# A change to a kernel

A Trainium2 kernel in raw Bass. Each change is traced through the code before it is run; then its result is given, and at the end why.

## The inputs

From the reference program:

~~~python
D_MODEL = 1024
BATCH = 1
SEQ = 128
DEPTH = 2
DEC_BATCH = 1
DEC_SEQ = 512
PAST_LEN = 256
GRID_W = 64
GLA_HEADS = 4
GLA_DV = D_MODEL // 8
GLA_DK = GLA_DV // 2
GLA_RANK = 16
GLA_TAU = 16.0
GLA_CHUNK = 32
GMLP_CHUNK = 128
GMLP_CH = 128
GMLP_GROUPS = (D_MODEL // 2) // GMLP_CH
ATTN_HEADS = 8
ATTN_KV_HEADS = 2
ATTN_HEAD_DIM = 64
ATTN_GROUP = ATTN_HEADS // ATTN_KV_HEADS
WINDOW = 128
ATTN_BLOCK = 128
ROPE_BASE = 10000.0
BRANCH_W = D_MODEL // 2
N_BRANCH = 3
N_GROUPS = 4
EXPERTS_PER_GROUP = 4
N_EXPERTS = N_GROUPS * EXPERTS_PER_GROUP
TOP_K_IN_GROUP = 2
EXPERT_FF = D_MODEL // 4
LN_EPS = 1e-5
IN_WIDTHS = (GLA_HEADS * GLA_DK, GLA_HEADS * GLA_DK, GLA_HEADS * GLA_DV, GLA_HEADS * GLA_DV,
             GLA_RANK, GLA_RANK, 2 * GMLP_GROUPS * GMLP_CH,
             ATTN_HEADS * ATTN_HEAD_DIM, ATTN_KV_HEADS * ATTN_HEAD_DIM, ATTN_KV_HEADS * ATTN_HEAD_DIM,
             N_BRANCH * D_MODEL)
IN_COLS = sum(IN_WIDTHS)
F32 = jnp.float32
~~~

The reference program's inputs, by name, type and shape:

~~~text
x_prompt: float32 [1, 128, 1024]
x_sample: float32 [1, 512, 1024]
state_gla: float32 [1, 2, 2, 4, 64, 128]
cache_k: float32 [1, 2, 256, 2, 64]
cache_v: float32 [1, 2, 256, 2, 64]
c: float32 [1, 1024]
c_ctx: float32 [1024]
ada_w: float32 [2, 1024, 6144]
ada_b: float32 [2, 6144]
w_in: float32 [2, 1024, 6432]
gla_gate_w: float32 [2, 2, 16, 256]
gla_gate_b: float32 [2, 2, 256]
gla_norm_g: float32 [2, 512]
gmlp_ln_g: float32 [2, 512]
gmlp_ln_b: float32 [2, 512]
gmlp_ws: float32 [2, 4, 128, 128]
gmlp_bs: float32 [2, 4, 128]
attn_sink: float32 [2, 8]
w_branch: float32 [2, 3, 512, 1024]
w_out: float32 [2, 1024, 1024]
ln1_g: float32 [2, 1024]
ln1_b: float32 [2, 1024]
ln2_g: float32 [2, 1024]
ln2_b: float32 [2, 1024]
router_group_w: float32 [2, 1024, 4]
router_group_b: float32 [2, 4]
router_expert_w: float32 [2, 1024, 16]
router_expert_b: float32 [2, 16]
expert_w_gate: float32 [2, 16, 1024, 256]
expert_w_up: float32 [2, 16, 1024, 256]
expert_w_down: float32 [2, 16, 256, 1024]
~~~

## The kernel

This version passes the check below. Parts that the changes do not touch are left out, as marked.

~~~python
from contextlib import ExitStack
import numpy as np
import concourse.bass as bass
from concourse import mybir
F32, I32, BF16 = mybir.dt.float32, mybir.dt.int32, mybir.dt.bfloat16
ALU, ACT, AXL = mybir.AluOpType, mybir.ActivationFunctionType, mybir.AxisListType
P = 128
D = 1024
KD = D // P
DEPTH = 2
T = 5
TOK = T * P
# ... lines 13 to 17 left out
GLA_TAU = 16.0
# ... lines 19 to 31 left out
MOD_FIRST, MOD_ALL = 8, 24
# ... lines 33 to 40 left out
    it = (T + 1) * p + t
    return names[it:it + 1] if it < 2 * T + 1 else names[it:]
def keys_beside(p, t):
    return range(KV_HEADS) if (p, t) == (1, 3) else ()
def rot_beside(u):
    return {0: (0, 1, 2), 2: (3, 4, 5)}.get(u, ())
def merge_step(m):
    run, q = divmod(m, 4)
    half, n = ((0, 1), (0, 0), (1, 1), (1, 0), (0, 2), (1, 2))[run]
    return half, n, q
def gates_beside(u):
    if u < 12:
        return u if u % 2 == 0 else None
    return {13: 12, 16: 14, 19: 16}.get(u)
def branches_beside(u):
    if u < 11:
# ... lines 57 to 64 stand in the diff
    local = [("new", m) for m in ([0] if n == 0 else range(max(1, n - 1), min(4, n + 1) + 1))]
    cached = [] if n == 0 else [("old", 0), ("old", 1)]
    return local + cached if n == 1 else cached + local
MERGE_STEPS = 24
GROUP = 32
STAGED = GROUP + 1
MOD_FROM = 4
def mod_beside(m):
    return MOD_FIRST + m - MOD_FROM if MOD_FROM <= m < MOD_FROM + MOD_ALL - MOD_FIRST else None
def mods_early(l, after):
    if l == DEPTH - 1:
        return ()
    return {("ak", 0): (0,), ("ak", 1): (1,), ("tok", 0): (2,), ("tok", 1): (3,), ("tok", 2): (4,), ("tok", 3): (5,), ("u", 1): (6, 7)}.get(after, ())
H_SUMMED = 4
def weights_summed(m, part):
    return H_SUMMED + m + part + 1
def kept_count(m, i):
    return 3 * (m // 2) + i + (2 if m >= 4 else 0)
def sum_count(l, b):
    return b + 1 if l < DEPTH - 1 else b - MOD_FIRST + 1
def by_scalar(t, h):
    return h == 0 or t < 3
def boundary_order():
    return [("sum", 2), ("hT", 0, 0), ("hT", 0, 1), ("sum", 3), ("hT", 1, 0), ("hT", 1, 1), ("sum", 4),
            ("hT", 2, 0), ("hT", 2, 1), ("hT", 3, 0), ("hT", 3, 1), ("hT", 4, 0), ("hT", 4, 1)]
def router_order(t):
    if t == 0:
        return []
    turned = [("h2T", t - 1, h) for h in range(2)]
    if t < T:
        return turned + ([("lg", t - 2)] if t >= 2 else [])
    return [("lg", T - 2)] + turned + [("lg", T - 1)]
def build_tables(l):
# ... lines 98 to 156 left out
    def gates(m):
        half, n, q = merge_step(m)
        block(("mg", half, n, q // 2), ("gate", half, n, q + 1))
        for i in (m, m + 1):
            if mod_beside(i) is not None:
                block(("ada", mod_beside(i)), ("mod", mod_beside(i)))
        block(("wb", half, n, q // 2), ("proj", half, n, q + 1))
        job("D", "gate", half, n, q)
        job("D", "gate", half, n, q + 1)
    def branch(m):
        job("D", "proj", *merge_step(m))
        if mod_beside(m) is not None:
            job("D", "mod", mod_beside(m))
    for u in range(UNITS // 2):
# ... lines 171 to 178 left out
        if gates_beside(u) is not None:
            gates(gates_beside(u))
        for m in branches_beside(u):
# ... lines 182 to 185 left out
    branch(MERGE_LATE)
    branch(MERGE_LATE + 1)
    for m in range(MERGE_LATE + 2, MERGE_STEPS, 2):
# ... lines 189 to 222 left out
    for j in range(NE + 3):
        block(("gate", j), ("gu", j))
# ... lines 225 to 281 left out
def build_program(nc, A):
    with ExitStack() as ctx:
# ... lines 284 to 291 left out
        mg = sb("mg", KD * TOK)
# ... lines 293 to 306 left out
        er = sb("er", 4 * 15)
# ... lines 308 to 315 left out
        mg3 = mg[:, :].rearrange("p (k t) -> p k t", k=KD)
# ... lines 317 to 346 left out
        QUARTER = 4 * HALF
# ... lines 348 to 352 left out
        ws1 = beside[:, QUARTER:QUARTER + 512].rearrange("p (k c) -> p k c", k=4)
        ht12 = [[quarter(mg[:, QUARTER * (2 + i):QUARTER * (3 + i)]) for i in range(2)],
# ... lines 355 to 380 left out
        yg = [[(mg, br)[w][:, D * t:D * (t + 1)] for w in range(2)] for t in range(T)]
        ysum = [ar[:, 5376 + D * i:5376 + D * (i + 1)] for i in range(2)]
        ys = ysum
        xgT = [mg[:, D * i:D * (i + 1)].rearrange("p (k s) -> p k s", k=KD) for i in range(2)]
        xg = [mg[:, 2048 + D * i:2048 + D * (i + 1)] for i in range(2)]
        silu, hid = mg[:, 4096:4352], mg[:, 4352:4608]
        hidT = [mg[:, 4608 + 256 * i:4864 + 256 * i].rearrange("p (f s) -> p f s", f=2) for i in range(2)]
# ... lines 388 to 395 left out
        class Layer:
            def __init__(self, l):
                def sem(name):
                    return ctx.enter_context(nc.semaphore(f"{name}_{l}"))
                self.jobs, self.number, self.moved, self.blocks, self.moe_block = TABLES[l]
                self.block_no = {name: n for n, (name, _) in enumerate(self.blocks)}
                self.filled, self.act_moved, self.dve_moved = sem("filled"), sem("act_moved"), sem("dve_moved")
                self.act_step, self.dve_step = sem("act_step"), sem("dve_step")
                if l:
                    self.first_scaled, self.out_stored = sem("first_scaled"), sem("out_stored")
                    self.std2_ready, self.x2_done = sem("std2_ready"), sem("x2_done")
                if l == DEPTH:
                    self.mean_ready = sem("mean_ready")
                    return
                if l:
                    self.rs_ready, self.x_norm, self.var2_ready = sem("rs_ready"), sem("x_norm"), sem("var2_ready")
                self.landed = [sem(f"landed{i}") for i in range(RING)]
                self.landed_beside = sem("landed_beside")
                self.summed, self.product, self.kept, self.gate_ready = (sem(n) for n in ("summed", "product", "kept", "gate_ready"))
                self.vectors_in, self.gates_in, self.mixer_in, self.router_in = (sem(n) for n in ("vectors_in", "gates_in", "mixer_in", "router_in"))
                self.acc_ready = sem("acc_ready")
                self.softplus, self.decay_ready, self.exp_ready, self.qk_ready = (
                    sem(n) for n in ("softplus", "decay_ready", "exp_ready", "qk_ready"))
                self.var_ready, self.std_ready, self.vn_ready = sem("var_ready"), sem("std_ready"), sem("vn_ready")
                self.rope_ready, self.states_in, self.square_ready, self.bra_ready = (
                    sem(n) for n in ("rope_ready", "states_in", "square_ready", "bra_ready"))
                self.exp_done, self.p_ready = sem("exp_done"), sem("p_ready")
                self.merged, self.brb_ready, self.x_back, self.ln_rows = sem("merged"), sem("brb_ready"), sem("x_back"), sem("ln_rows")
                self.x1_done, self.h2_ready, self.masks_ready, self.route_ready, self.scattered = (
                    sem(n) for n in ("x1_done", "h2_ready", "masks_ready", "route_ready", "scattered"))
                self.gexp_in, self.gexp = sem("gexp_in"), sem("gexp")
                self.silu_ready = sem("silu_ready")
                self.xg_in = [sem(f"xg_in{i}") for i in range(2)]
                self.y_stored = [sem(f"y_stored{i}") for i in range(2)]
                self.mod_staged, self.mod_rows_in = [sem(f"mod_staged{i}") for i in range(2)], sem("mod_rows_in")
                self.experts_done, self.h2_stored = sem("experts_done"), sem("h2_stored")
                self.kv_out, self.states_out = sem("kv_out"), sem("states_out")
                self.first_in = [sem(f"first_in{w}") for w in range(2)]
                self.yg_in = [sem(f"yg_in{t}") for t in range(1, T)]
            def slot(self, key):
                return PS[:, self.number[key] % 4, :]
            def wait_filled(self, eng, key, more=0):
                eng.wait_ge(self.filled, self.number[key] + 1 + more)
                return self.slot(key)
# ... lines 440 to 452 left out
            def moe_slot(self, s, part):
                return self.expert_in((3 * s + part) % HOME_PARTS)[0]
# ... lines 455 to 459 left out
            def wait_block(self, pe, name, more=0):
                n = self.block_no[name]
                if n >= self.moe_block:
                    n -= self.moe_block
                    landed, before = self.expert_in(n % HOME_PARTS)
                    pe.wait_ge(landed, 16 * (before + n // HOME_PARTS + 1) + more)
                    return None
                pe.wait_ge(self.landed[n % RING], 16 * (n // RING + 1) + more)
                return self.ring_slot(name)
# ... lines 469 to 510 left out
        chunk_home = [mg[:, 0:BLK], mg[:, BLK:2 * BLK], br[:, 0:BLK], br[:, BLK:2 * BLK], br[:, 2 * BLK:3 * BLK],
# ... lines 512 to 536 left out
        def start(block):
            @block.scalar
            def _(act):
# ... lines 540 to 553 left out
                for k in SCALAR_FEATURES:
                    nc.scalar.activation(h3[:, k, 0:P], h3[:, k, 0:P], ACT.Identity, scale=mod3[:, 8 + k, 1:2], bias=mod3[:, k, 1:2])
                    nc.scalar.activation(h3[:, k, P:TOK], h3[:, k, P:TOK], ACT.Identity, scale=mod3[:, 8 + k, 0:1], bias=mod3[:, k, 0:1])\
# ... lines 557 to 633 left out
        def first_rows_scaled(act, was, on):
            act.wait_ge(was.first_in[0], 16 * 3)
            nc.scalar.activation(ysum[0], yg[0][0], ACT.Copy, scale=R["w1"][:, 0:1]).then_inc(on.first_scaled, 1)
            act.wait_ge(was.yg_in[0], 16 * 2)
            nc.scalar.activation(ysum[1], yg[1][0], ACT.Copy, scale=R["w1"][:, 1:2]).then_inc(on.first_scaled, 1)
        def tile_normalised(act, on, t):
# ... lines 640 to 642 left out
            nc.scalar.activation(x3[:, t, :], x3[:, t, :], ACT.Identity, scale=st[:, 50 + t:51 + t], bias=st[:, 56 + t:57 + t])\
# ... lines 644 to 677 left out
        def finish(block, was, on):
# ... lines 679 to 691 left out
            def _(act):
                step = Steps(act, on.act_step)
                first_rows_scaled(act, was, on)
                for t in range(T):
                    act.wait_ge(on.mean_ready, t + 1)
                    step(nc.scalar.activation(squares, x3[:, t, :], ACT.Square, bias=st[:, 56 + t:57 + t], accum_out=st[:, 12 + t:13 + t]))
                    nc.scalar.activation(st[:, 40 + t:41 + t], st[:, 12 + t:13 + t], ACT.Sqrt, scale=1.0 / D, bias=eps).then_inc(on.std2_ready, 1)
            @block.vector
            def _(dve):
                step = Steps(dve, on.dve_step)
                V = nc.vector
                for t in range(T + 1):
                    if t < T:
                        x = x3[:, t, :]
                        out = experts_scaled(dve, step, was, on, t)
                        step(V.tensor_tensor_reduce(out=x, in0=x, in1=out, scale=1.0, scalar=0.0, op0=ALU.add, op1=ALU.add,
# ... lines 708 to 717 left out
        def layer(block, l, was, on):
            next_layer = l + 1
            def block_source(l, name):
                kind = name[0]
                if kind == "ada":
                    return A["ada_w"][next_layer if name[1] < MOD_FIRST else l, :, 256 * name[1]:256 * (name[1] + 1)].rearrange("(k p) c -> p k c", p=P)
# ... lines 724 to 728 left out
                if kind == "mg":
# ... lines 730 to 733 left out
            def _(sp):
# ... lines 735 to 750 left out
                def strip_load(e, s, part, home):
                    at = HOME * home + BLK * part
                    sp.dma_start(store[:, at:at + BLK],
                                 A[("expert_w_gate", "expert_w_up")[part]][l, e, :, :].rearrange("(p k) f -> p (k f)", p=P))\
                        .then_inc(on.moe_slot(s, part), 16)
# ... lines 756 to 762 left out
                for i in (0, 5, 1, 2, 3, 4):
                    e, part = divmod(i, 3)
                    on.wait_filled(sp, ("gate",) + merge_step(MERGE_STEPS - 1) if i == RING else on.blocks[on.moe_block + i - RING][1])
                    if part < 2:
                        strip_load(e, e, part, e)
                    else:
                        down_load(e, e, e)
                for e in range(2, NE):
# ... lines 771 to 773 left out
                    for part in range(2):
                        strip_load(e, e % 2, part, e % HOMES)
# ... lines 776 to 788 left out
                with sp.If(extra > 0):
                    e = sp.value_load(exi[0:1, NE:NE + 1], min_val=0, max_val=NE - 1)
                    on.wait_filled(sp, ("gu", NE - 2))
                    for part in range(2):
                        strip_load(e, 0, part, 0)
# ... lines 794 to 797 left out
                with sp.If(extra > 1):
                    pairs = sp.value_load(exi[0:1, TILES:TILES + 1], min_val=NE // 2, max_val=TILES // 2 - 1)
                    with sp.Fori(NE // 2, TILES // 2 - 1) as i:
                        with sp.If(i < pairs):
                            for j in (NE + 1, NE + 2):
# ... lines 803 to 805 left out
                                for part in range(2):
                                    strip_load(e, j % 2, part, j % 2)
# ... lines 808 to 828 left out
            def _(pool):
# ... lines 830 to 847 left out
                        pool.dma_start(pieces[:, at:at + half, :], cst("att_mask")[:, 0:2 * P].unsqueeze(1).to_broadcast([P, half, 2 * P]))\
                            .then_inc(zeroed, 16)
                else:
                    for t in range(T):
                        pool.wait_ge(on.x2_done, t + 1)
                        pool.dma_start(y_out[P * t:P * (t + 1), :], x3[:, t, :]).then_inc(on.out_stored, 16)
                for c in range(4):
                    on.wait_moved(pool, ("kv", c))
                    pool.dma_start(A["new_state"][l, c // 2, 2 * (c % 2):2 * (c % 2) + 2, :, :].rearrange("h k v -> (h k) v"),
                                   t1[:, c, 0, :]).then_inc(on.states_out, 16)
                on.wait_moved(pool, ("ckv", 0))
                pool.dma_start(A["new_k"][l, :, :], kvt[:, 0, 0:P]).then_inc(on.kv_out, 16)
                pool.dma_start(A["new_v"][l, :, :], kvt[:, 0, P:2 * P]).then_inc(on.kv_out, 16)
                pool.wait_ge(on.states_out, 16 * 4)
# ... lines 862 to 871 stand in the diff
                        pool.wait_ge(on.mod_staged[b % 2], 16 * (2 * ((b - MOD_FIRST) // 2) + 2))
                        bias_load(b + 2)
                for staged_rows in on.mod_staged:
                    pool.wait_ge(staged_rows, 16 * (MOD_ALL - MOD_FIRST))
                on.wait_filled(pool, ("pv", UNITS // 2 - 1))
                for v, (vector, cond) in enumerate(((0, 1), (0, 0), (2, 1), (2, 0), (1, 1), (1, 0))):
                    pool.dma_start(bcA[:, v, :] if v < 2 else bcB[:, v - 2, :], mod_rows[vector, cond, :].partition_broadcast(P))\
# ... lines 879 to 884 stand in the diff
                    pool.wait_ge(on.out_stored, 16 * T)
                pool.wait_ge(on.merged, KD)
                on.wait_moved(pool, ("mod", MOD_ALL - 1))
                pool.dma_start(x3, y_out.rearrange("(t p) d -> p t d", p=P)).then_inc(on.x_back, 16)
                pool.wait_ge(on.h2_stored, 16 * T)
                if l == 0:
                    pool.wait_ge(zeroed, 16 * 2)
                def listed_rows(s):
                    pool.indirect_dma_start(xg[s % 2], None, rows_h2, bass.IndirectOffsetOnAxis(ap=idxi[:, s:s + 1], axis=0))\
                        .then_inc(on.first_in[s % 2], 16)
                pool.wait_ge(on.route_ready, FIRST_LISTED)
                listed_rows(0)
                pool.wait_ge(on.route_ready, PLACES)
# ... lines 898 to 927 left out
            def _(pe):
# ... lines 929 to 979 left out
                def modulation(b, sums):
                    ps = on.wait_slot(pe, ("mod", b))
                    pe.wait_ge(on.acc_ready, sum_count(l, b))
                    if b < MOD_FIRST:
# ... lines 984 to 1010 left out
                for c in range(5):
                    if c < 4:
                        pe.wait_ge(on.qk_ready, c + 1)
# ... lines 1014 to 1139 left out
                    last.then_inc(on.filled, 1)
                def product(out, w, h, first, last_one):
                    for k in range(4):
                        last = mm(out, w[:, k, :], h[:, k, :], first and k == 0, last_one and k == 3)
                    return last
                def gates(m):
                    half, n, q = merge_step(m)
                    w = view(on.wait_block(pe, ("mg", half, n, q // 2)), KD)
                    pair = m // 2
                    turn1, turn2 = ht12[m // 8 > 0]
                    x = on.wait_slot(pe, ("gate", half, n, q))
                    left, right = x[:, 0:HALF], x[:, 512:512 + HALF]
                    product(left, w[:, 0:4, 0:P], h11, True, True).then_inc(on.product, 1)
                    product(right, w[:, 4:8, 0:P], h21, True, True).then_inc(on.product, 1)
                    y = on.wait_slot(pe, ("gate", half, n, q + 1))
                    low, high = y[:, 0:HALF], y[:, 512:512 + HALF]
                    pe.wait_ge(on.summed, weights_summed(m, 0))
                    if m == 8:
                        pe.wait_ge(on.kept, kept_count(4, 0))
                    product(low, ws1, turn1, True, True).then_inc(on.product, 1)
                    product(high, w[:, 4:8, P:2 * P], ht4, True, True)
                    pe.wait_ge(on.summed, weights_summed(m, 1))
                    pe.wait_ge(on.kept, kept_count(m, 1))
                    product(left, w[:, 0:4, 0:P], turn2, False, True).then_inc(on.product, 1)
                    pe.wait_ge(on.kept, kept_count(m, 2))
                    product(low, w[:, 4:8, 0:P], h22, False, True)
                    pe.wait_ge(on.kept, kept_count(m, 3))
                    product(left, w[:, 0:4, P:2 * P], h12, False, True).then_inc(on.filled, 2)
                def branch(m):
                    half, n, q = merge_step(m)
                    if n == 0:
                        pe.wait_ge(on.bra_ready, GLA_H)
                    elif n == 1:
                        pe.wait_ge(on.brb_ready, 4)
                    else:
                        on.wait_moved(pe, ("pv", UNITS // 2 - 1))
                    w = view(on.wait_block(pe, ("wb", half, n, q // 2))[:, 0:4 * 256], 4)
                    feature_major(("proj", half, n, q), w, br3, slice(P * (q % 2), P * (q % 2) + P), 4 * n)
                    if mod_beside(m) is not None:
                        modulation(mod_beside(m), acc)
                for u in range(UNITS // 2):
# ... lines 1181 to 1190 left out
                    if gates_beside(u) is not None:
                        gates(gates_beside(u))
                    for m in branches_beside(u):
# ... lines 1194 to 1201 left out
                branch(MERGE_LATE)
                branch(MERGE_LATE + 1)
                for m in range(MERGE_LATE + 2, MERGE_STEPS, 2):
# ... lines 1205 to 1258 left out
                def lanes_gate_up(s):
                    on.wait_moved(pe, ("xg", s))
                    on.wait_block(pe, ("gate", s))
# ... lines 1262 to 1290 left out
                def gate_up(j, n):
                    on.wait_moved(pe, ("xg", j), 4 * n)
                    on.wait_block(pe, ("gate", j), 16 * n)
# ... lines 1294 to 1372 left out
            def _(act):
                step = Steps(act, on.act_step)
                def f(out, in_, func, **kw):
                    return nc.scalar.activation(out, in_, func, **kw)
# ... lines 1377 to 1384 left out
                if l:
                    def features_moved(t):
                        c = 1 if t == 0 else 0
                        for h in range(2):
                            if by_scalar(t, h):
                                ps = on.wait_filled(act, ("hT", t, h))
                                for k in range(4 * h, 4 * h + 4):
                                    last = f(h3[:, k, P * t:P * (t + 1)], ps[:, P * (k - 4 * h):P * (k - 4 * h + 1)], ACT.Identity,
                                             scale=mod3[:, 8 + k, c:c + 1], bias=mod3[:, k, c:c + 1])
# ... lines 1394 to 1398 left out
                            features_moved(t - 1)
                    features_moved(T - 1)
                ps = on.wait_filled(act, ("lr",))
                f(lr[0:32, 0:HALF], ps[0:32, 0:HALF], ACT.Copy)
                moved(f(lr[64:96, 0:HALF], ps[64:96, 0:HALF], ACT.Copy))
                for c in range(2):
                    ps = on.wait_filled(act, ("aq", c))
                    moved(f(tok2(aqk[:, c, :]), ps2(ps), ACT.Copy, scale=DK ** -0.5))
                on.wait_moved(act, ("vec",))
                if l:
                    act.wait_ge(on.x2_done, T)
                for c in range(4):
                    ps = on.wait_filled(act, ("z", c))
                    if c:
                        act.wait_ge(on.qk_ready, c)
                    f(tok2(bufA), ps2(ps), ACT.Abs, bias=vec[:, V_GB + c:V_GB + c + 1]).then_inc(on.softplus, 1)
                    act.wait_ge(on.softplus, 2 * c + 1)
                    step(f(bufA, bufA, ACT.Exp, scale=-1.0))
                    f(bufA, bufA, ACT.Ln, bias=1.0).then_inc(on.softplus, 1)
                    name, dst = ("vtok", vtok) if c < 2 else ("av", av)
                    if l and c == 0:
                        act.wait_ge(on.out_stored, 16 * T)
                    for t in range(T):
                        ps = on.wait_filled(act, (name, c % 2, t))
                        moved(f(dst[:, t, 256 * (c % 2):256 * (c % 2 + 1)], ps[:, 0:256], ACT.Gelu_apprx_tanh if c < 2 else ACT.Copy))
                    act.wait_ge(on.decay_ready, c + 1)
                    f(bufA, bufB, ACT.Exp, scale=1.0 / GLA_TAU)
                    f(bufM, bufB, ACT.Exp, scale=-1.0 / GLA_TAU)
                    f(er[:, 15 * c:15 * c + 15], er[:, 15 * c:15 * c + 15], ACT.Exp, scale=1.0 / GLA_TAU).then_inc(on.exp_ready, 1)
                for c in range(4):
                    ps = on.wait_filled(act, ("ktok", c))
                    if c >= 2:
                        on.wait_filled(act, ("kv", c - 2))
                    moved(f(ktok[c % 2], ps[:, 0:TOK], ACT.Copy))
                    ps = on.wait_filled(act, ("u", c))
                    moved(f(tok2(br3[:, 4 + c, :]), ps2(ps), ACT.Gelu_apprx_tanh))
                    if c == 0:
                        act.wait_ge(on.var_ready, T)
                        f(st[:, 40:45], st[:, 12:22].rearrange("p (t v) -> p t v", v=2)[:, :, 1], ACT.Sqrt, bias=eps).then_inc(on.std_ready, 1)
                ps = on.wait_filled(act, ("wsT",))
                moved(f(wsT[:, :], ps[:, 0:512], ACT.Copy))
                ps = on.wait_filled(act, ("kcT",))
                moved(f(kcT.rearrange("p g t -> p (g t)"), ps[:, 0:512], ACT.Copy))
                for p in range(PAIRS):
                    for t in range(T + 1):
                        for name, c in late_projections(p, t):
# ... lines 1445 to 1454 left out
                def head_roots(heads):
                    for h in heads:
                        ps = on.wait_filled(act, ("ms", h))
                        step(f(tok2(sq[h % 2]), ps2(ps), ACT.Ln, scale=1.0 / DV, bias=eps))
                    for h in heads:
                        moved(f(sq[h % 2], sq[h % 2], ACT.Exp, scale=-0.5))
# ... lines 1461 to 1463 left out
                def gate_parts(m):
                    half, n, q = merge_step(m)
                    pair = m // 2
                    x, y = on.slot(("gate", half, n, q)), on.slot(("gate", half, n, q + 1))
                    act.wait_ge(on.product, 4 * pair + 1)
                    if m:
                        on.wait_moved(act, ("proj",) + merge_step(m - 1))
                    f(sig[0][:, 0:HALF], x[:, 0:HALF], ACT.Copy).then_inc(on.kept, 1)
                    act.wait_ge(on.product, 4 * pair + 3)
                    f(sig[1][:, HALF:TOK], y[:, 0:HALF], ACT.Copy).then_inc(on.kept, 1)
                    act.wait_ge(on.product, 4 * pair + 4)
                    f(sig[0][:, HALF:TOK], x[:, 0:HALF], ACT.Copy).then_inc(on.kept, 1)
                    on.wait_filled(act, ("gate", half, n, q + 1))
                    f(sig[1][:, 0:HALF], x[:, 0:HALF], ACT.Copy).then_inc(on.gate_ready, 1)
                def gates_opened(m):
                    act.wait_ge(on.gate_ready, 5 * (m // 2) + 3)
                    for i in range(2):
                        f(sig[i], sig[i], ACT.Sigmoid).then_inc(on.gate_ready, 1)
                for u in range(UNITS // 2):
                    for i in (2 * u, 2 * u + 1):
                        keys = keys_of(i // HEADS) + 1
                        on.wait_moved(act, ("s", i))
                        f(pbuf[i % 4][:, 0:keys], pbuf[i % 4][:, 0:keys], ACT.Exp, scale=-1.0, bias=sm[:, i % 4:i % 4 + 1],
# ... lines 1487 to 1491 left out
                    if u == 3:
                        act.wait_ge(on.bra_ready, GLA_H)
                        act.wait_ge(on.summed, H_SUMMED)
                    if 3 <= u < 5:
                        f(ht12[1][u - 3], ht12[0][u - 3], ACT.Copy).then_inc(on.kept, 1)
                    if gates_beside(u) is not None:
# ... lines 1498 to 1504 left out
                    if gates_beside(u) is not None:
                        gates_opened(gates_beside(u))
                for m in range(MERGE_LATE + 2, MERGE_STEPS, 2):
# ... lines 1508 to 1520 left out
                f(R["ge"], R["ge"], ACT.Exp).then_inc(on.gexp, 1)
                act.wait_ge(on.gexp_in, 2)
                f(R["dq"], R["dq"], ACT.Exp).then_inc(on.gexp, 1)
# ... lines 1524 to 1573 left out
            def _(dve):
# ... lines 1575 to 1580 left out
                def tt(out, a, b, op):
                    return V.tensor_tensor(out, a, b, op)
# ... lines 1583 to 1589 left out
                def normalise(x, t):
                    step(V.tensor_scalar(x, x, st[:, 12 + 2 * t:13 + 2 * t], st[:, 50 + t:51 + t], ALU.subtract, ALU.mult))
# ... lines 1592 to 1599 left out
                def modulation(b):
                    ps = on.wait_filled(dve, ("mod", b))
                    if b < MOD_FIRST:
                        moved(first_mod(b, ps))
                        return
                    dve.wait_ge(on.mod_staged[b % 2], 16 * (2 * ((b - MOD_FIRST) // 2) + 1))
# ... lines 1606 to 1630 left out
                    row_sums(step, on.wait_block(dve, ("ada", b)), sums[b % 2]).then_inc(on.acc_ready, 1)
                def early(after):
                    for b in mods_early(l, after):
                        modulation(b)
                if l < DEPTH - 1:
                    conditioned(0, first_acc)
                for c in range(2):
                    ps = on.wait_filled(dve, ("ak", c))
                    moved(V.tensor_copy(tok2(aqk[:, 2 + c, :]), ps2(ps)))
                    if l < DEPTH - 1 and c == 0:
                        conditioned(1, first_acc)
                    early(("ak", c))
                if l < DEPTH - 1:
                    conditioned(2, first_acc)
                for c in range(4):
                    d = c // 2
                    ps = on.wait_filled(dve, ("z", c))
                    dve.wait_ge(on.softplus, 2 * c + 1)
                    moved(V.tensor_scalar(tok2(bufM), ps2(ps), vec[:, V_GB + c:V_GB + c + 1], 0.0, ALU.add, ALU.min))
                    on.wait_moved(dve, ("z", c))
                    dve.wait_ge(on.softplus, 2 * c + 2)
                    step(tt(bufM, bufM, bufA, ALU.subtract))
                    if d == 0:
                        step(V.tensor_tensor_scan(bufB, cst("run"), bufM, 0.0, ALU.mult, ALU.add))
                    else:
                        step(V.tensor_tensor_scan(bufB[:, ::-1], cst("run"), bufM[:, ::-1], 0.0, ALU.mult, ALU.add))
                    B3 = bufB.rearrange("p (t s) -> p t s", t=T)
                    e3 = er[:, 15 * c:15 * c + 15].rearrange("p (a t) -> p a t", a=3)
                    end = P - 1 if d == 0 else 0
                    step(V.tensor_copy(e3[:, 0, :], B3[:, :, P // 2]))
                    step(V.tensor_copy(e3[:, 2, :], B3[:, :, end]))
                    step(tt(e3[:, 1, :], e3[:, 2, :], e3[:, 0, :], ALU.subtract))
                    tt(B3, B3, bc(e3[:, 0, :].unsqueeze(2), [P, T, P]), ALU.subtract).then_inc(on.decay_ready, 1)
                    if l < DEPTH - 1:
                        conditioned(3 + c, first_acc)
                    dve.wait_ge(on.exp_ready, c + 1)
                    tt(mg3[:, c, :], aqk[:, c % 2, :], bufA, ALU.mult)
                    tt(mg3[:, 4 + c, :], aqk[:, 2 + c % 2, :], bufM, ALU.mult).then_inc(on.qk_ready, 1)
                    early(("tok", c))
                if l < DEPTH - 1:
                    conditioned(7, first_acc)
                on.wait_moved(dve, ("vtok", 1, T - 1))
                for t in range(T):
                    stats(vtok[:, t, :], t, 512, on.var_ready, 0)
                dve.wait_ge(on.std_ready, 1)
                step(V.reciprocal(st[:, 50:55], st[:, 40:45]))
                ones_at = CONST["ones"][0]
                V.tensor_copy(counting[:, :], const[:, ones_at:ones_at + 2 * P])
                V.tensor_copy(ids[:, :], cst("ids"))
                for t in range(T):
                    normalise(vtok[:, t, :], t)
                dve.wait_ge(on.mixer_in, 16 * N_MIXER)
# ... lines 1683 to 1695 left out
                for c in range(4):
                    d = c // 2
                    e3 = er[:, 15 * c:15 * c + 15].rearrange("p (a t) -> p a t", a=3)
# ... lines 1699 to 1722 left out
                for p in range(PAIRS):
                    for t in range(T + 1):
# ... lines 1725 to 1732 left out
                            if name == "cq":
                                ps = on.wait_filled(dve, ("cq", c))
                                moved(V.tensor_copy(tok2(br3[:, 8 + c, :]), ps2(ps)))
                            elif name == "ckv":
                                ps = on.wait_filled(dve, ("ckv", c))
                                moved(V.tensor_copy(kvt[:, c, :], ps[:, 0:256]))
                        for g in keys_beside(p, t):
                            ps = on.wait_filled(dve, ("kT", g))
                            moved(V.tensor_copy(kT[:, g, :], ps[:, 0:TOK]))
                        if (p, t) == (PAIRS - 1, T - 1):
                            turn1, turn2 = ht12[0]
                            tt(turn1, h12, h11, ALU.subtract).then_inc(on.summed, 1)
                            dve.wait_ge(on.summed, 1)
# ... lines 1746 to 1758 stand in the diff
                    dve.wait_ge(on.summed, weights_summed(m, 0))
                    dve.wait_ge(on.product, 4 * (m // 2) + 1)
                    step(tt(w[:, 0:4, 0:P], ws1, w[:, 0:4, 0:P], ALU.subtract))
                    dve.wait_ge(on.product, 4 * (m // 2) + 2)
                    tt(w[:, 4:8, 0:P], w[:, 4:8, 0:P], w[:, 0:4, 0:P], ALU.subtract).then_inc(on.summed, 1)
                def gate_parts_added(m, part):
                    half, n, q = merge_step(m)
                    pair = m // 2
                    x, y = on.slot(("gate", half, n, q)), on.slot(("gate", half, n, q + 1))
                    if part == 0:
                        dve.wait_ge(on.product, 4 * pair + 2)
                        dve.wait_ge(on.kept, kept_count(m, 1))
                        tt(sig[0][:, 0:HALF], x[:, 512:512 + HALF], sig[0][:, 0:HALF], ALU.add)
                        return
                    on.wait_filled(dve, ("gate", half, n, q + 1))
                    dve.wait_ge(on.kept, kept_count(m, 3))
                    tt(sig[0][:, HALF:TOK], y[:, 0:HALF], sig[0][:, HALF:TOK], ALU.add).then_inc(on.gate_ready, 1)
                    dve.wait_ge(on.gate_ready, 5 * pair + 2)
                    tt(sig[1][:, HALF:TOK], x[:, 0:HALF], sig[1][:, HALF:TOK], ALU.add)
                    tt(sig[1][:, 0:HALF], y[:, 512:512 + HALF], sig[1][:, 0:HALF], ALU.add).then_inc(on.dve_moved, 2)
                    on.wait_moved(dve, ("gate", half, n, q + 1))
                    dve.sem_inc(on.gate_ready, 1)
                def pair_gated(m):
                    ada, ada1 = mod_beside(m), mod_beside(m + 1)
                    if ada is not None:
                        conditioned(ada, acc)
                    gate_parts_added(m, 0)
                    if ada1 is not None:
                        step(row_sums(step, on.wait_block(dve, ("ada", ada1)), acc[ada1 % 2], range(0, KD // 2)))
                    gate_parts_added(m, 1)
# ... lines 1789 to 1795 stand in the diff
                    step(V.scalar_tensor_tensor(out=oT[:, h, :], in0=oT[:, h, :], scalar=vec[:, V_NORM + h:V_NORM + h + 1],
                                                   in1=sq[h % 2], op0=ALU.mult, op1=ALU.mult))
                    tt(br3[:, h, :], br3[:, h, :], oT[:, h, :], ALU.mult).then_inc(on.bra_ready, 1)
                dve.wait_ge(on.states_out, 16 * 4)
                def gated(m):
                    half, n, q = merge_step(m)
                    key = ("proj", half, n, q)
                    out = tok2(mg3[:, 4 * half + q, :])
                    ps = on.wait_filled(dve, key)
                    dve.wait_ge(on.gate_ready, 5 * (m // 2) + 4 + m % 2)
                    if n == 1:
                        moved(tt(out, ps2(ps), tok2(sig[m % 2]), ALU.mult))
                    else:
                        moved(tt(tok2(gtmp), ps2(ps), tok2(sig[m % 2]), ALU.mult))
# ... lines 1810 to 1816 left out
                    if mod_beside(m) is not None:
# ... lines 1818 to 1822 left out
                for u in range(UNITS // 2):
                    both = (2 * u, 2 * u + 1)
                    for i in both:
# ... lines 1826 to 1832 left out
                        moved(V.tensor_tensor_reduce(out=pbuf[i % 4][:, 0:keys], in0=ps[:, 0:keys], in1=mask_of(n), scale=-(HD ** -0.5),
                                                     scalar=own, op0=ALU.add, op1=ALU.min, accum_out=sm[:, i % 4:i % 4 + 1]))
                    for i in both:
                        keys = keys_of(i // HEADS)
                        dve.wait_ge(on.exp_done, i + 1)
                        step(V.reciprocal(sm[:, 8 + i % 4:9 + i % 4], sm[:, 4 + i % 4:5 + i % 4]))
                        V.tensor_scalar(pbuf[i % 4][:, 0:keys], pbuf[i % 4][:, 0:keys], sm[:, 8 + i % 4:9 + i % 4], None, ALU.mult)\
                            .then_inc(on.p_ready, 1)
                    for head in heads_beside(u):
                        head_gated(head)
                    for c in rot_beside(u):
                        rotated(c)
                    if gates_beside(u) is not None:
                        weights_summed_last(gates_beside(u))
                    if u:
# ... lines 1848 to 1866 stand in the diff
                    on.wait_moved(dve, ("mod", MOD_FIRST - 1))
                    step(V.tensor_scalar(mod[:, 16:32], mod[:, 16:32], 1.0, None, ALU.add))
                    gain, shift = (vec[:, V_LN + KD * i:V_LN + KD * (i + 1)].unsqueeze(2) for i in range(2))
                    step(tt(st[:, 0:16].rearrange("p (k c) -> p k c", c=2), mod3[:, 8:16, :], bc(shift, [P, KD, 2]), ALU.mult))
                    step(tt(mod3[:, 0:8, :], mod3[:, 0:8, :], st[:, 0:16].rearrange("p (k c) -> p k c", c=2), ALU.add))
                    step(tt(mod3[:, 8:16, :], mod3[:, 8:16, :], bc(gain, [P, KD, 2]), ALU.mult))
                dve.wait_ge(on.merged, KD)
                dve.wait_ge(on.mod_rows_in, 16 * 6)
                dve.wait_ge(on.ln_rows, 16 * 2)
                def eight(row):
                    return row.rearrange("p (k q) -> p k q", k=KD)
                gain1, shift1 = bcA[:, 2, :], bcA[:, 3, :]
                for c in range(2):
                    step(tt(eight(gain2[c]), by_eighth(bcB[:, c, :]), by_eighth(gain1), ALU.mult))
# ... lines 1881 to 1883 left out
                def residual(t):
                    x = x3[:, t, :]
                    step(V.scalar_tensor_tensor(out=x, in0=x, scalar=st[:, 12 + 2 * t:13 + 2 * t], in1=gain1, op0=ALU.subtract, op1=ALU.mult))
# ... lines 1887 to 1892 left out
                for t in range(T):
# ... lines 1894 to 1909 left out
                    step(V.scalar_tensor_tensor(out=eight(out), in0=by_eighth(x3[:, t, :]), scalar=st[:, 12 + 2 * t:13 + 2 * t],
                                                in1=eight(gain2[c]), op0=ALU.subtract, op1=ALU.mult))
# ... lines 1912 to 1938 left out
                tt(ge, lg[:, :, 0:NG], bc(R["gm"].unsqueeze(2), [P, T, NG]), ALU.subtract).then_inc(on.gexp_in, 1)
                tt(R["dq"], R["m2"], R["m1"], ALU.subtract).then_inc(on.gexp_in, 1)
# ... lines 1941 to 1968 left out
                step(tt(first, lane, over, ALU.subtract))
                step(V.scalar_tensor_tensor(out=held, in0=slot[:, HOMES - 1:HOMES - 1 + NE], scalar=NE + 1.0, in1=first, op0=ALU.min, op1=ALU.subtract))
                step(V.scalar_tensor_tensor(out=held, in0=held, scalar=0.0, in1=over, op0=ALU.max, op1=ALU.min))
                step(tt(left, halves, held, ALU.subtract))
# ... lines 1973 to 1975 left out
                step(tt(back, end, left, ALU.subtract))
                step(V.scalar_tensor_tensor(out=back, in0=held, scalar=-0.5, in1=back, op0=ALU.mult, op1=ALU.add))
                step(tt(jump, first, ramp, ALU.subtract))
# ... lines 1979 to 1991 left out
                step(tt(el3, el3, at3, ALU.subtract))
# ... lines 1993 to 2097 left out
~~~

## The check

Each version is built for the chip and then run in the instruction-level simulator with its race detector on. The run must end, and the outputs must be finite and agree with the reference within bounds. A version can fail by a data race, a semaphore race, a deadlock, NaN or inf, wrong values, a read of memory that it has not written, or a refusal by the build. The simulator fills memory that was never written with NaN and refuses most reads of bytes that still belong to an earlier tile. The race detector takes semaphore waits and drains, with what follows from them, as order. Queue order serves between TensorE's matmuls and transposes, except in the row-tile case below; on another engine it does not order a compute instruction's write after an earlier compute instruction's read, whatever the distance. It also counts as data races, when nothing orders them, two engines on one PSUM bank and 32-partition quadrant, reads included; two matmuls from different row tiles of one tiling mode into one bank and quadrant; and two Pool instructions in which different Q7 cores both read or both write the same 16 partitions, the cores being counted from each operand's start partition. A wait on an engine's compute instruction covers its earlier compute instructions. Most reads of SBUF or PSUM bytes last written under another tensor's name are refused, padding included.

## Change 1, to the kernel above

~~~diff
--- before.py
+++ after.py
@@ -57,8 +57,6 @@
         return (u - 1, u) if u % 2 else ()
     return {11: (10,), 12: (11,), 14: (12,), 15: (13,), 17: (14,), 18: (15,)}.get(u, ())
 MERGE_LATE = 16
-def next_pair(branches):
-    return next((m + 1 for m in branches if m % 2 and m + 1 < MERGE_STEPS), None)
 def heads_beside(u):
     return {0: (0, 1), 2: (2, 3)}.get(u, ())
 def key_tiles(n):
@@ -862,10 +860,22 @@
                 pool.wait_ge(on.kv_out, 16 * 2)
                 def bias_load(b):
                     pool.dma_start(staged[b % 2], A["ada_b"][l, 256 * b:256 * (b + 1)].partition_broadcast(STAGED)).then_inc(on.mod_staged[b % 2], 16)
+                def weights_summed_first(m):
+                    half, n, q = merge_step(m)
+                    w = on.wait_block(pool, ("mg", half, n, q // 2)).rearrange("p (k c) -> p k c", k=KD)
+                    if m:
+                        on.wait_filled(pool, ("gate",) + merge_step(m - 1))
+                    nc.gpsimd.tensor_tensor(ws1, w[:, 0:4, P:2 * P], w[:, 4:8, P:2 * P], ALU.add)
+                    nc.gpsimd.tensor_tensor(w[:, 0:4, P:2 * P], w[:, 0:4, 0:P], w[:, 0:4, P:2 * P], ALU.subtract).then_inc(on.summed, 1)
                 pool.wait_ge(on.states_in, 4)
                 for b in range(MOD_FIRST, MOD_FIRST + 2):
                     bias_load(b)
+                weights_summed_first(0)
+                weights_summed_first(2)
+                weights_summed_first(4)
                 for b in range(MOD_FIRST, MOD_ALL):
+                    if b % 2 == 0:
+                        weights_summed_first(b - MOD_FIRST + MOD_FROM + 2)
                     on.wait_moved(pool, ("mod", b))
                     pool.dma_start(mod_rows[b // 4 - 2, :, 256 * (b % 4):256 * (b % 4 + 1)], staged[b % 2][0:STAGED:GROUP, :]).then_inc(on.mod_staged[b % 2], 16)
                     if b + 2 < MOD_ALL:
@@ -879,6 +889,7 @@
                         .then_inc(on.mod_rows_in, 16)
                 pool.dma_start(bcA[:, 2, :], A["ln1_g"][l, :].partition_broadcast(P)).then_inc(on.ln_rows, 16)
                 pool.dma_start(bcA[:, 3, :], A["ln1_b"][l, :].partition_broadcast(P)).then_inc(on.ln_rows, 16)
+                weights_summed_first(MERGE_STEPS - 2)
                 if l == 0:
                     pool.wait_ge(x_copied, 16)
                 else:
@@ -1746,13 +1757,6 @@
                             tt(turn2, h22, turn1, ALU.subtract).then_inc(on.summed, 1)
                             dve.wait_ge(on.summed, 2)
                             tt(ht4, h21, turn2, ALU.subtract).then_inc(on.summed, 1)
-                def weights_summed_first(m):
-                    half, n, q = merge_step(m)
-                    w = on.wait_block(dve, ("mg", half, n, q // 2)).rearrange("p (k c) -> p k c", k=KD)
-                    if m:
-                        on.wait_filled(dve, ("gate",) + merge_step(m - 1))
-                    tt(ws1, w[:, 0:4, P:2 * P], w[:, 4:8, P:2 * P], ALU.add)
-                    tt(w[:, 0:4, P:2 * P], w[:, 0:4, 0:P], w[:, 0:4, P:2 * P], ALU.subtract).then_inc(on.summed, 1)
                 def weights_summed_last(m):
                     half, n, q = merge_step(m)
                     w = on.ring_slot(("mg", half, n, q // 2)).rearrange("p (k c) -> p k c", k=KD)
@@ -1789,7 +1793,6 @@
                     if ada1 is not None:
                         row_sums(step, on.ring_slot(("ada", ada1)), acc[ada1 % 2], range(KD // 2, KD)).then_inc(on.acc_ready, 1)
                 tt(h12, h22, h12, ALU.subtract).then_inc(on.summed, 1)
-                weights_summed_first(0)
                 def head_gated(h):
                     on.wait_moved(dve, ("ms", h))
                     on.wait_moved(dve, ("ag", h))
@@ -1848,19 +1851,14 @@
                         values_moved(u - 1)
                     if gates_beside(u) is not None:
                         pair_gated(gates_beside(u))
-                    if next_pair(branches_beside(u)) is not None:
-                        weights_summed_first(next_pair(branches_beside(u)))
                     for m in branches_beside(u):
                         gated(m)
                 values_moved(UNITS // 2 - 1)
-                weights_summed_first(MERGE_LATE + 2)
                 gated(MERGE_LATE)
                 gated(MERGE_LATE + 1)
                 for m in range(MERGE_LATE + 2, MERGE_STEPS, 2):
                     weights_summed_last(m)
                     pair_gated(m)
-                    if m + 2 < MERGE_STEPS:
-                        weights_summed_first(m + 2)
                     gated(m)
                     gated(m + 1)
                 if l < DEPTH - 1:
~~~

### Trace

1. The diff by hunk.
 - Hunk 1 drops `next_pair`.
 - Hunk 2 defines `weights_summed_first` on the Pool queue. It reads ring block `("mg", ...)`, writes `ws1` and `w[:, 0:4, P:2*P]`, and increments `on.summed`. It is called for m = 0, 2, 4 before the `mod` loop, then at even b for `b - MOD_FIRST + MOD_FROM + 2`.
 - Hunk 3 calls it for m = 22 after the `ln_rows` loads.
 - Hunk 4 removes the vector-queue definition.
 - Hunk 5 removes the call for m = 0 after the `h12` subtraction.
 - Hunk 6 removes the calls in the unit loop, before `gated(MERGE_LATE)` and in the late loop.

2. Coverage of m. MOD_FIRST = 8, MOD_ALL = 24, MOD_FROM = 4, so the loop argument is b - 2: b = 8 gives 6, b = 10 gives 8, and b = 22 gives 20. With 0, 2, 4 before and 22 after, every even m from 0 to 22 occurs once. No increment is lost, and `next_pair` has no other printed user.

3. Does the Pool queue block forever? `weights_summed_first(2)` waits for gate 1, which comes from `gates(0)`. That needs `summed` 5 and 6: the Pool work for m = 0 and `weights_summed_last(0)`. Neither needs the later Pool work. m = 4 waits for `gates(2)` likewise. The bias loads for b = 8 and 9 are issued before this. At b = 8, m = 6 waits for `gates(4)`, then `("mod", 8)` comes with m = 4.
 A middle trip: at b = 14, m = 12 is reached after `("mod", 13)`, which belongs to m = 9, at u = 9; `gates(12)` runs at u = 13.
 The last trips: at b = 22, m = 20 follows `("mod", 21)`, belonging to m = 17. m = 22 follows `("mod", 23)`, belonging to m = 19, plus the staged stores and `("pv", UNITS // 2 - 1)`, all before m = 22 is needed. The printed waits show no cycle.

4. Operands. `nc.gpsimd.tensor_tensor` takes `ws1` and ring views, all SBUF. The Trainium skill, on the GPSIMD engine, says that each core serves its own 16 partitions and that only PSUM is out of its reach. Both instructions span the same partitions on the same cores, so no cross-core hand-over occurs. The second instruction writes the half that the first read and reads that half itself. The vector queue carried the identical pair, and no `step` stood between them there. On the Pool queue the pair remains a possible write-after-read complaint under queue order. That suspicion stays secondary.

5. Reuse of `ws1` for m = 2. The old readers are `product(low, ws1, ...)` and `tt(w[:, 0:4, 0:P], ws1, ...)` in `weights_summed_last(0)`. The latter is followed by the increment that makes 6. The tensor queue waits for `weights_summed(0, 1)` = 6 before its last products, and these raise `filled`. The Pool waits for that fill, so both readers are done. This also orders the `summed` increments from m = 2 onward: Pool's 7 follows vector's 6, and vector's 8 follows `wait_ge(on.summed, weights_summed(2, 0))` = 7.

6. The start of the count is different. The vector queue raises `summed` at turn1, turn2, `ht4` and `h12`, meant to give 1, 2, 3 and 4. It waits within them: `dve.wait_ge(on.summed, 1)` before turn2 reads turn1, and `dve.wait_ge(on.summed, 2)` before `ht4` reads turn2. H_SUMMED = 4, and `weights_summed(0, 0)` = 5 is the value m = 0 is meant to bring. Before the change the call for m = 0 stood on the same queue after `tt(h12, h22, h12, ...).then_inc(on.summed, 1)`, so the fifth increment was last.

7. Does the Pool wait for those four increments? For m = 0 the `if m:` guard skips the `filled` wait. What remains is `wait_block(pool, ("mg", ...))`, meaning that the DMA of the block has landed, plus the earlier `states_out`, `kv_out` and `pool.wait_ge(on.states_in, 4)`. No printed Pool wait names `summed`. The lines that raise `states_in` are left out. The name and the count of 4 fit the per-c work before the pair loop, while turn1 stands at `(PAIRS - 1, T - 1)` inside that loop.

8. Could the landing of mg block 0 imply the four? A ring load depends on the slot's previous block having been consumed. RING is 5, as the load order `(0, 5, 1, 2, 3, 4)` with `i == RING` shows. The preceding blocks belong to projections, filled by the tensor queue. Their fills show that matmuls finished, not that the vector queue finished `h12`, whose subtraction follows the whole pair loop with no consumer wait before `gates(0)`. The exact block list is left out, but no printed wait makes it follow the `h12` increment.

9. The consequence with numbers. Suppose Pool's m = 0 increment arrives before turn1 completes: `summed` becomes 1, `dve.wait_ge(on.summed, 1)` passes, and turn2 may read turn1 while it is still being written. The Trainium skill on the Vector engine says a same-engine read after a write is not safe without a semaphore. If it arrives between turn1 and turn2, the wait for 2 passes one increment early. The same threshold can be met by different increments from two engines. Even if it arrives only after `ht4`, ACT's wait for H_SUMMED = 4 could be met without `h12`, though by u = 3 other waits cover it.

10. Does the total correct itself? `weights_summed(0, 0)` = 5 needs all five increments in any order, so the readers on the tensor queue stay correct. The waits for 1 and 2 are the exposed ones, and nothing between the two queues closes them.

11. Weighing. Deadlock, coverage and `ws1` reuse close. The mixed increments of `summed` at counts 1 to 4 are the first fault met: the waits for 1 and 2 can be satisfied by Pool's unordered increment. A data race on turn1 or turn2 is its consequence, and the Pool write-after-read pair is a lesser candidate. The forecast is a semaphore race on `summed`.

Verdict before the run: it fails with a semaphore race (chance of passing: 10 in 100).

### Result

The version failed with a semaphore race.

~~~text
SemaphoreRace: DVE (I-6956) waits for semaphore $126 summed_0 >= 1, which can be met by Pool (I-653) (incremented it to 1) and also by DVE (I-6954) (incremented it to 2): on hardware the wait may pass after either.
~~~

## Trying a fix

Step 9 found it: DVE's wait for `summed_0 >= 1` is met by its own turn1 increment (I-6954) or Pool's m = 0 increment (I-653). Pool must first wait for all four DVE increments. Step 4's unordered Pool pair needs a wait too.

~~~diff
--- before.py
+++ after.py
@@ -76,5 +76,5 @@
 H_SUMMED = 4
 def weights_summed(m, part):
-    return H_SUMMED + m + part + 1
+    return H_SUMMED + 3 * (m // 2) + part + 2
 def kept_count(m, i):
     return 3 * (m // 2) + i + (2 if m >= 4 else 0)
@@ -866,5 +866,7 @@
                     if m:
                         on.wait_filled(pool, ("gate",) + merge_step(m - 1))
-                    nc.gpsimd.tensor_tensor(ws1, w[:, 0:4, P:2 * P], w[:, 4:8, P:2 * P], ALU.add)
+                    pool.wait_ge(on.summed, weights_summed(m, 0) - 2)
+                    nc.gpsimd.tensor_tensor(ws1, w[:, 0:4, P:2 * P], w[:, 4:8, P:2 * P], ALU.add).then_inc(on.summed, 1)
+                    pool.wait_ge(on.summed, weights_summed(m, 0) - 1)
                     nc.gpsimd.tensor_tensor(w[:, 0:4, P:2 * P], w[:, 0:4, 0:P], w[:, 0:4, P:2 * P], ALU.subtract).then_inc(on.summed, 1)
                 pool.wait_ge(on.states_in, 4)
~~~

For m = 0 Pool waits for 4, then brings 5 and 6; DVE brings 7. Later pairs add three each, every increment following the previous one, and all printed readers use `weights_summed`. The second Pool wait orders the overwrite after the read. No semaphore is added. The DVE increments need no later Pool work, so no cycle appears. A left-out count on `summed`, or another hidden race, remains the risk. Chance of passing: 83 in 100.

The patched version passed the check.

The run confirms that the patched version passes; it was not run on a chip. The patch cures the fault. Neither added wait was tested alone. It gives up Pool's early start on m = 0, whose work now waits for the vector queue's `h12` subtraction. The forecast's "all printed readers use `weights_summed`" is false: DVE waits for 1 and 2 and ACT for `H_SUMMED`.

## Why change 1 failed

A wait for at least a count must not be meetable by an increment that is ordered neither after the wait nor after the increments that it counts. Pool's m = 0 increment is such an increment for DVE's wait for 1. Before the change, in the printed lines, the vector queue alone raised `summed`, and `weights_summed_first(0)` stood behind `h12`, so its queue order kept the fifth increment last.

A chip could be harmed (not run): turn2 reads turn1 on the same engine, and the Trainium skill's Vector engine page measures stale data in a read straight after a write with no semaphore.

The trace in hindsight. Steps 6, 7 and 9 decided it: waits for 1 and 2, no Pool wait behind turn1, and Pool's increment arriving first as 1.

The arithmetic of steps 2 and 5 holds: m = b - 2, and the original `weights_summed` gives 5, 6 and 7.

Step 8 rested on unprinted block lists and on a value of `RING` inferred from the load order; step 7 rested on the unprinted lines that raise `states_in`. The result confirms that neither orders Pool's m = 0 increment behind turn1's.

The data race of step 11 could follow from the same early pass, but the message reports none, and the patched version passed. The patch also put a wait inside the Pool pair of step 4. The same pair stood on the vector queue with no wait between in the starting version, which passed, so the statement before the patch that the pair "needs a wait too" is not shown.

To carry over. When an increment moves to another engine's queue, list every wait on that semaphore, low thresholds included. For each wait that is not meant to count the moved increment, check that this increment is ordered after the wait or after the increments that the wait counts.
